# A change to a kernel

A Trainium2 kernel in Tile. Each change is traced through the code before it is run; then its result is given, and at the end why.

## The inputs

From the reference program:

~~~python
D_MODEL = 1024
BATCH = 1
SEQ = 256
DEPTH = 4
N_MIXERS = 3
N_RET = (DEPTH + 2) // 3
N_MOBA = (DEPTH + 1) // 3
N_DIFF = DEPTH // 3
RET_HEADS = 4
RET_DK = D_MODEL // RET_HEADS
RET_DV = 2 * RET_DK
RET_CHUNK = 128
ROPE_BASE = 10000.0
ATTN_HEADS = 16
HEAD_DIM = D_MODEL // ATTN_HEADS
MOBA_BLOCK = 256
MOBA_TOPK = 3
MOBA_Q_CHUNK = 16
DIFF_HEADS = ATTN_HEADS // 2
DIFF_V_DIM = 2 * HEAD_DIM
ATTN_Q_BLOCK = 128
REL_BUCKETS = 32
REL_MAX_EXACT = REL_BUCKETS // 2
REL_MAX_DISTANCE = 1024
D_FF = 4 * D_MODEL
EPS = 1e-6
NEG = -1e30
kernel_name = "hybrid_retention_moba_diffattn_trunk"
_drawn_inputs = setup_inputs
def setup_inputs(seed: int = 0) -> dict:
    key = jax.random.key(seed)
    ks = jax.random.split(key, 18)
    def nrm(k, shape, scale):
        return jax.random.normal(k, shape, jnp.float32) * scale
    D = D_MODEL
    ret_in = 2 * RET_HEADS * RET_DK + 2 * RET_HEADS * RET_DV
    return {
        "x": nrm(ks[0], (BATCH, SEQ, D), 1.0),
        "rel_bias": nrm(ks[1], (REL_BUCKETS, ATTN_HEADS), 0.5),
        "norm1": 1.0 + nrm(ks[2], (DEPTH, D), 0.02),
        "norm2": 1.0 + nrm(ks[3], (DEPTH, D), 0.02),
        "w_up": nrm(ks[4], (DEPTH, D, D_FF), D ** -0.5),
        "w_down": nrm(ks[5], (DEPTH, D_FF, D), D_FF ** -0.5),
        "ret_w_in": nrm(ks[6], (N_RET, D, ret_in), D ** -0.5),
        "ret_w_out": nrm(ks[7], (N_RET, RET_HEADS * RET_DV, D), (RET_HEADS * RET_DV) ** -0.5),
        "moba_w_in": nrm(ks[8], (N_MOBA, D, 3 * ATTN_HEADS * HEAD_DIM), D ** -0.5),
        "moba_q_norm": 1.0 + nrm(ks[9], (N_MOBA, HEAD_DIM), 0.02),
        "moba_k_norm": 1.0 + nrm(ks[10], (N_MOBA, HEAD_DIM), 0.02),
        "moba_w_out": nrm(ks[11], (N_MOBA, ATTN_HEADS * HEAD_DIM, D), (ATTN_HEADS * HEAD_DIM) ** -0.5),
        "diff_w_in": nrm(ks[12], (N_DIFF, D, 3 * ATTN_HEADS * HEAD_DIM), D ** -0.5),
        "diff_q_norm": 1.0 + nrm(ks[13], (N_DIFF, HEAD_DIM), 0.02),
        "diff_k_norm": 1.0 + nrm(ks[14], (N_DIFF, HEAD_DIM), 0.02),
        "diff_lambda": nrm(ks[15], (N_DIFF, 4, HEAD_DIM), 0.1),
        "diff_subln": 1.0 + nrm(ks[16], (N_DIFF, DIFF_V_DIM), 0.02),
        "diff_w_out": nrm(ks[17], (N_DIFF, DIFF_HEADS * DIFF_V_DIM, D), (DIFF_HEADS * DIFF_V_DIM) ** -0.5),
    }
def setup_inputs(seed=0):
    import zlib
    import numpy as np
    out = dict(_drawn_inputs(seed))
    spreads = {}
    factors = {'moba_q_norm': 8.0,
     'moba_k_norm': 8.0,
     'diff_q_norm': 8.0,
     'diff_k_norm': 8.0,
     'diff_subln': 8.0}
    for name, (base, spread) in spreads.items():
        noise = np.random.default_rng([zlib.crc32(name.encode()), seed]).standard_normal(out[name].shape)
        drawn = base * np.exp(spread * noise) if base else spread * noise
        out[name] = __import__('jax').numpy.asarray(drawn.astype(out[name].dtype))
    for name, factor in factors.items():
        out[name] = (out[name] * factor).astype(out[name].dtype)
    return out
~~~

## The kernel

This version passes the check below.

~~~python
import math
from contextlib import ExitStack
import numpy as np
import concourse.bass as bass
import concourse.tile as tile
from concourse import mybir
from concourse._compat import with_exitstack
F32 = mybir.dt.float32
F32R = mybir.dt.float32r
I32 = mybir.dt.int32
AF = mybir.ActivationFunctionType
OP = mybir.AluOpType
AX = mybir.AxisListType
P = 128
S = 256
D = 1024
DEPTH = 4
DFF = 4096
KC = D // P
RH, RDK, RDV = 4, 256, 512
AH, HD = 16, 64
NB_REL = 32
EPS = 1e-6
NEG = -1e30
GL = 384
ROWS = 96
@with_exitstack
def trunk(ctx, tc, x_in, rel_bias, norm1, norm2, w_up, w_down, ret_w_in, ret_w_out,
          moba_w_in, moba_q_norm, moba_k_norm, moba_w_out,
          diff_w_in, diff_q_norm, diff_k_norm, diff_lambda, diff_subln, diff_w_out,
          c_ident, c_rot, c_decay, c_bucket, c_mask, out):
    nc = tc.nc
    PE, ACT, DVE, POOL = nc.tensor, nc.scalar, nc.vector, nc.gpsimd
    PSUM = bass.MemoryType.PSUM
    const = ctx.enter_context(tc.tile_pool(name="const", bufs=1))
    wp = ctx.enter_context(tc.tile_pool(name="wp", bufs=1))
    mp = ctx.enter_context(tc.tile_pool(name="mp", bufs=1))
    pm = ctx.enter_context(tc.tile_pool(name="pm", bufs=4, space=PSUM))
    pa = ctx.enter_context(tc.tile_pool(name="pa", bufs=4, space=PSUM))
    dram = ctx.enter_context(tc.tile_pool(name="dram", bufs=1, space=bass.MemoryType.DRAM))
    ctx.enter_context(tc.manual_schedule())
    NRAW, NPC, LA = 3, 5, 4
    def mm_bank(name):
        return pm.tile([P, 512], F32, tag="mm", name=name)
    def aux_bank(name):
        return pa.tile([P, 512], F32, tag="aux", name=name)
    pending = []
    clock = [0, 0]
    def later(n, fn, *a):
        clock[1] += 1
        pending.append((clock[0] + n, clock[1], fn, a))
    def run_due():
        while True:
            due = sorted(p for p in pending if p[0] <= clock[0])
            if not due:
                return
            p = due[0]
            pending.remove(p)
            p[2](*p[3])
    def tick():
        clock[0] += 1
        run_due()
    specs = []
    def ap2(w, off, dims):
        return bass.AP(tensor=w.tensor, offset=w.offset + off, ap=dims)
    def spec_a(w, base, pitch, c0):
        specs.append((ap2(w, base + c0, [[pitch, P], [P * pitch, 8], [1, 256]]), 8, 256))
    def spec_b(w, base, pitch, c0):
        for kh in range(2):
            specs.append((ap2(w, base + kh * 512 * pitch + c0,
                              [[pitch, P], [P * pitch, 4], [1, 512]]), 4, 512))
    def spec_o(w, base, r0):
        specs.append((ap2(w, base + r0 * D, [[D, P], [P * D, 2], [1, D]]), 2, D))
    def spec_mlp(l):
        def up(s):
            spec_a(w_up, l * D * DFF, DFF, s * 256)
        def down(s):
            spec_o(w_down, l * DFF * D, s * 256)
        up(0)
        for s in range(16):
            if s + 1 < 16:
                up(s + 1)
            down(s)
    for l in range(DEPTH):
        j = l // 3
        if l % 3 == 0:
            pitch, base = 6144, j * D * 6144
            for h in range(RH):
                spec_a(ret_w_in, base, pitch, h * 256)
                spec_a(ret_w_in, base, pitch, 1024 + h * 256)
                spec_b(ret_w_in, base, pitch, 2048 + h * 512)
                spec_b(ret_w_in, base, pitch, 4096 + h * 512)
            for s in range(8):
                spec_o(ret_w_out, j * 2048 * D, s * 256)
        else:
            wi, wo = (moba_w_in, moba_w_out) if l % 3 == 1 else (diff_w_in, diff_w_out)
            for c in (0, 1024, 2048, 512, 1536, 2560):
                spec_b(wi, j * D * 3072, 3072, c)
            for s in range(4):
                spec_o(wo, j * D * D, s * 256)
        spec_mlp(l)
    raws, pieces = {}, {}
    nxt = [0, 0, 0]
    def load_raw():
        i = nxt[0]
        if i >= len(specs):
            return
        nxt[0] += 1
        src, a, b = specs[i]
        raws[i] = wp.tile([P, a, b], F32, tag="raw", name="raw", bufs=NRAW)
        nc.sync.dma_start(raws[i], src)
    def split_piece():
        i = nxt[1]
        r = i // 2
        if r >= len(specs):
            return
        nxt[1] += 1
        _, a, b = specs[r]
        half = raws[r][:, (i % 2) * (a // 2):(i % 2 + 1) * (a // 2), :]
        hi = wp.tile([P, a // 2, b], F32R, tag="hi", name="whi", bufs=NPC)
        lo = wp.tile([P, a // 2, b], F32R, tag="lo", name="wlo", bufs=NPC)
        ACT.activation(hi, half, AF.Copy)
        DVE.tensor_tensor(lo, half, hi.bitcast(F32), op=OP.subtract)
        pieces[i] = (hi, lo)
        if i % 2 == 1:
            load_raw()
    def advance():
        while nxt[1] <= nxt[2] + LA and nxt[1] // 2 < len(specs):
            split_piece()
    def take():
        p = pieces.pop(nxt[2])
        nxt[2] += 1
        return p
    ident = const.tile([P, P], F32, name="ident")
    ACT.dma_start(ident, c_ident)
    rows = mp.tile([P, P], F32, tag="pt", name="rows", bufs=6)
    DVE.memset(rows, 0.0)
    X = const.tile([P, 2, D], F32, name="X")
    xf = x_in.rearrange("b s d -> (b s) d")
    for t in range(2):
        nc.sync.dma_start(X[:, t, :], xf[t * P:(t + 1) * P, :])
    ACT.dma_start(rows[0:32, :], norm1.rearrange("l (c p) -> (l c) p", p=P))
    ACT.dma_start(rows[32:64, :], norm2.rearrange("l (c p) -> (l c) p", p=P))
    for i, w in enumerate((moba_q_norm, moba_k_norm, diff_q_norm, diff_k_norm)):
        for g in range(2):
            POOL.dma_start(rows[64 + i:65 + i, g * HD:(g + 1) * HD], w)
    POOL.dma_start(rows[68:69, :], diff_subln)
    for _ in range(NRAW):
        load_raw()
    rot = const.tile([P, 2, S], F32, name="rot")
    ACT.dma_start(rot, c_rot.rearrange("a p s -> p a s"))
    decay = const.tile([P, RH, S], F32, name="decay")
    ACT.dma_start(decay, c_decay.rearrange("h p s -> p h s"))
    rb = const.tile([NB_REL, AH], F32, name="rb")
    POOL.dma_start(rb, rel_bias)
    cos_b = rot[:, 0:1, :].to_broadcast([P, 2, S])
    sin_b = rot[:, 1:2, :].to_broadcast([P, 2, S])
    W = const.tile([P, P], F32, name="W")
    wps = aux_bank("wps")
    PE.transpose(wps[:, :P], rows, ident)
    DVE.tensor_copy(W, wps[:, :P])
    qsc = const.tile([P, 4], F32, name="qsc")
    lam_init = 0.8 - 0.6 * math.exp(-0.3 * 2)
    DVE.tensor_scalar(qsc[:, 0:1], W[:, 64:65], HD ** -0.5, None, op0=OP.mult)
    DVE.tensor_scalar(qsc[:, 1:2], W[:, 66:67], HD ** -0.5, None, op0=OP.mult)
    DVE.tensor_scalar(qsc[:, 2:3], W[:, 68:69], 1.0 - lam_init, None, op0=OP.mult)
    def wn(l, which, k):
        c = 32 * which + l * KC + k
        return W[:, c:c + 1]
    def small(name, shape):
        return mp.tile(shape, F32, tag="sm_" + name, name=name, bufs=3)
    def rsqrt(y, v, name):
        t = small(name + "_t", list(v.shape))
        DVE.tensor_scalar(y.bitcast(I32), v.bitcast(I32), -0.5, 1597463007.0, op0=OP.mult, op1=OP.add)
        for _ in range(3):
            DVE.tensor_tensor(t, y, y, op=OP.mult)
            DVE.scalar_tensor_tensor(t, t, -0.5, v, op0=OP.mult, op1=OP.mult)
            DVE.scalar_tensor_tensor(y, t, 1.5, y, op0=OP.add, op1=OP.mult)
    junk = const.tile([P, D], mybir.dt.bfloat16, name="junk")
    st = {}
    def norm_new():
        st["hi"] = mp.tile([P, KC, S], F32R, tag="xhi", name="xhi")
        st["lo"] = mp.tile([P, KC, S], F32R, tag="xlo", name="xlo")
    def norm_quarter(l, which, c, t):
        ps = aux_bank("xt")
        for i in range(4):
            k = c * 4 + i
            PE.transpose(ps[:, i * P:(i + 1) * P], X[:, t, k * P:(k + 1) * P], ident)
        for i in range(4):
            k = c * 4 + i
            hi = st["hi"][:, k, t * P:(t + 1) * P]
            src = ps[:, i * P:(i + 1) * P]
            ACT.activation(hi, src, AF.Copy, scale=wn(l, which, k))
            DVE.scalar_tensor_tensor(st["lo"][:, k, t * P:(t + 1) * P], src, wn(l, which, k),
                                     hi.bitcast(F32), op0=OP.mult, op1=OP.subtract)
    def rms(which):
        ss = small("ss", [P, 2])
        for t in range(2):
            ACT.activation(junk, X[:, t, :], AF.Square, accum_out=ss[:, t:t + 1])
        me = small("me", [P, 2])
        DVE.tensor_scalar(me, ss, 1.0 / D, EPS, op0=OP.mult, op1=OP.add)
        st["me"] = me
        r2 = small("r2", [P, 2])
        DVE.reciprocal(r2, me)
        st["r2"] = r2
        if which == 0:
            r = small("r", [P, 2])
            rsqrt(r, me, "r")
            st["r"] = r
    def passes(ps, ah, al, bh, bl, first, last):
        PE.matmul(ps, lhsT=ah, rhs=bh, start=first, stop=False, skip_group_check=True)
        PE.matmul(ps, lhsT=ah, rhs=bl, start=False, stop=False, skip_group_check=True)
        PE.matmul(ps, lhsT=al, rhs=bh, start=False, stop=last, skip_group_check=True)
    def mm_a(ps, half, first_of_phase=False):
        advance()
        hi, lo = take()
        for m in range(2):
            for kk in range(4):
                k = half * 4 + kk
                passes(ps[:, m * S:(m + 1) * S], hi[:, kk, m * P:(m + 1) * P], lo[:, kk, m * P:(m + 1) * P],
                       st["hi"][:, k, :], st["lo"][:, k, :],
                       half == 0 and m == 0 and kk == 0, half == 1 and m == 1 and kk == 3)
            if first_of_phase and m == 0:
                tick()
        tick()
    def mm_b(pst, q):
        advance()
        hi, lo = take()
        for kk in range(2):
            k = q * 2 + kk
            for t in range(2):
                tt = slice(t * P, (t + 1) * P)
                passes(pst[t], st["hi"][:, k, tt], st["lo"][:, k, tt], hi[:, kk, :], lo[:, kk, :],
                       q == 0 and kk == 0, q == 3 and kk == 1)
    QUARTERS = ((0, 0), (0, 1), (1, 0), (1, 1))
    def acc_new():
        st["acc"] = {q: mm_bank("acc") for q in QUARTERS}
    def mm_o(q, piece, src, first, last):
        c, t = q
        hi, lo = piece
        uh, ul = src
        tt = slice(t * P, (t + 1) * P)
        cc = slice(c * 512, (c + 1) * 512)
        passes(st["acc"][q], uh[:, tt], ul[:, tt], hi[:, 0, cc], lo[:, 0, cc], first, last)
    def out_piece(src, first):
        advance()
        pc = take()
        for q in QUARTERS:
            mm_o(q, pc, src, first, False)
        tick()
    def finish(srcs, r2, nxt_norm):
        advance()
        pcs = [take() for _ in srcs]
        if nxt_norm is not None:
            norm_new()
        for q in QUARTERS:
            for i, (pc, src) in enumerate(zip(pcs, srcs)):
                mm_o(q, pc, src, False, i == len(srcs) - 1)
            c, t = q
            xs = X[:, t, c * 512:(c + 1) * 512]
            ps = st["acc"][q]
            if r2 is None:
                DVE.tensor_tensor(xs, ps, xs, op=OP.add)
            else:
                DVE.scalar_tensor_tensor(xs, ps, r2[:, t:t + 1], xs, op0=OP.mult, op1=OP.add)
            if nxt_norm is None:
                nc.sync.dma_start(out.rearrange("b s d -> (b s) d")[t * P:(t + 1) * P, c * 512:(c + 1) * 512], xs)
            else:
                later(1, norm_quarter, nxt_norm[0], nxt_norm[1], c, t)
            if q != QUARTERS[-1]:
                tick()
        if nxt_norm is not None:
            later(4, rms, nxt_norm[1])
    def mlp(l):
        U = {}
        def act_u(s, ps):
            u = mp.tile([P, 512], F32, tag="t2k", name="u", bufs=4)
            ACT.activation(u, ps, AF.Relu)
            DVE.scalar_tensor_tensor(u, ps, 0.0, u, op0=OP.max, op1=OP.mult)
            uh = mp.tile([P, 2, S], F32R, tag="uh", name="uh", bufs=2)
            ul = mp.tile([P, 2, S], F32R, tag="ul", name="ul", bufs=2)
            uf = u.rearrange("p (m s) -> p m s", m=2)
            ACT.activation(uh, uf, AF.Copy)
            DVE.tensor_tensor(ul, uf, uh.bitcast(F32), op=OP.subtract)
            U[s] = [(uh[:, m, :], ul[:, m, :]) for m in range(2)]
        def up(s):
            ps = aux_bank("up")
            mm_a(ps, 0, s == 0)
            mm_a(ps, 1)
            act_u(s, ps)
        up(0)
        acc = False
        for s in range(16):
            if s + 1 < 16:
                up(s + 1)
            if not acc:
                acc_new()
                acc = True
            if s < 15:
                for m in range(2):
                    out_piece(U[s][m], s == 0 and m == 0)
                del U[s]
            else:
                finish(U[s], st["r2"], (l + 1, 0) if l + 1 < DEPTH else None)
    def retention(l):
        OT = {}
        def rotary(ps, dst):
            v = ps.rearrange("p (m s) -> p m s", m=2)
            a = mp.tile([P, 2, S], F32, tag="t2k", name="ra", bufs=4)
            b = mp.tile([P, 2, S], F32, tag="t2k", name="rb_", bufs=4)
            DVE.tensor_tensor(a, v, cos_b, op=OP.mult)
            DVE.tensor_tensor(b, v, sin_b, op=OP.mult)
            DVE.tensor_tensor(dst[:, 0, :], a[:, 0, :], b[:, 1, :], op=OP.subtract)
            DVE.tensor_tensor(dst[:, 1, :], b[:, 0, :], a[:, 1, :], op=OP.add)
        def scores(h, e):
            ps = aux_bank("s")
            qk = e["qk"]
            for jt, (o, n) in enumerate(((0, S), (P, P))):
                c0 = jt * S
                for c in range(2):
                    PE.matmul(ps[:, c0:c0 + n], lhsT=qk[:, 2 + c, jt * P:(jt + 1) * P],
                              rhs=qk[:, c, o:S], start=c == 0, stop=c == 1)
            s = mp.tile([P, GL], F32, tag="pt", name="s", bufs=6)
            for jt, n in ((0, S), (1, P)):
                c0 = jt * S
                DVE.scalar_tensor_tensor(s[:, c0:c0 + n], ps[:, c0:c0 + n], st["r2"][:, jt:jt + 1],
                                         decay[:, h, :n], op0=OP.mult, op1=OP.mult)
            e["s"] = s
        def av(h, e):
            s, v = e["s"], e["v"]
            o = [aux_bank("o") for _ in range(2)]
            PE.matmul(o[0], lhsT=s[:, 0:P], rhs=v[:, 0, :], start=True, stop=True)
            PE.matmul(o[1], lhsT=s[:, P:S], rhs=v[:, 0, :], start=True, stop=False)
            PE.matmul(o[1], lhsT=s[:, S:GL], rhs=v[:, 1, :], start=False, stop=True)
            so = small("so", [P, 2])
            for t in range(2):
                ACT.activation(junk[:, :512], o[t], AF.Square, accum_out=so[:, t:t + 1])
            m = small("om", [P, 2])
            DVE.tensor_tensor(m, so, st["r2"], op=OP.mult)
            DVE.tensor_scalar(m, m, 1.0 / RDV, EPS, op0=OP.mult, op1=OP.add)
            f = small("of", [P, 2])
            rsqrt(f, m, "of")
            DVE.tensor_tensor(f, f, st["r"], op=OP.mult)
            e["o"], e["f"] = o, f
        def gate(h, e, pst):
            g = mp.tile([P, 2, 512], F32, tag="p4k", name="g", bufs=6)
            for t in range(2):
                r = st["r"][:, t:t + 1]
                ACT.activation(g[:, t, :], pst[t], AF.Sigmoid, scale=r)
                DVE.scalar_tensor_tensor(g[:, t, :], pst[t], r, g[:, t, :], op0=OP.mult, op1=OP.mult)
            e["g"] = g
        def gated(h, e, t):
            go = mp.tile([P, 512], F32, tag="t2k", name="go", bufs=4)
            DVE.scalar_tensor_tensor(go, e["o"][t], e["f"][:, t:t + 1], e["g"][:, t, :],
                                     op0=OP.mult, op1=OP.mult)
            e["go", t] = go
        def to_feat(h, e, t):
            if h not in OT:
                OT[h] = (mp.tile([P, 4, S], F32R, tag="ot%d" % h, name="oh"),
                         mp.tile([P, 4, S], F32R, tag="ol%d" % h, name="ol"))
            ps = aux_bank("oT")
            for i in range(4):
                PE.transpose(ps[:, i * P:(i + 1) * P], e["go", t][:, i * P:(i + 1) * P], ident)
            v = ps.rearrange("p (i s) -> p i s", i=4)
            hi = OT[h][0][:, :, t * P:(t + 1) * P]
            lo = OT[h][1][:, :, t * P:(t + 1) * P]
            ACT.activation(hi, v, AF.Copy)
            DVE.tensor_tensor(lo, v, hi.bitcast(F32), op=OP.subtract)
        for h in range(RH):
            e = {}
            qk = mp.tile([P, 4, S], F32, tag="p4k", name="qk", bufs=6)
            e["qk"] = qk
            for w in range(2):
                ps = aux_bank("qk")
                mm_a(ps, 0, h == 0 and w == 0)
                mm_a(ps, 1)
                rotary(ps, qk[:, 2 * w:2 * w + 2, :])
            later(2, scores, h, e)
            for w in range(2):
                pst = [mm_bank("vg") for _ in range(2)]
                for q in range(4):
                    mm_b(pst, q)
                    tick()
                if w == 0:
                    v = mp.tile([P, 2, 512], F32, tag="p4k", name="v", bufs=6)
                    for t in range(2):
                        ACT.activation(v[:, t, :], pst[t], AF.Copy)
                    e["v"] = v
                    later(1, av, h, e)
                else:
                    gate(h, e, pst)
                    for t in range(2):
                        gated(h, e, t)
                        later(2, to_feat, h, e, t)
        acc_new()
        for c in range(14):
            h, i = divmod(c, 4)
            out_piece((OT[h][0][:, i, :], OT[h][1][:, i, :]), c == 0)
        finish([(OT[3][0][:, i, :], OT[3][1][:, i, :]) for i in (2, 3)], None, (l, 1))
    BT = {}
    def build_bias():
        g = dram.tile([AH, GL], F32, name="gd")
        bk = mp.tile([NB_REL, GL], F32, tag="pt", name="bk", bufs=6)
        POOL.dma_start(bk, c_bucket)
        msk = mp.tile([AH, GL], F32, tag="pt", name="msk", bufs=6)
        POOL.dma_start(msk, bass.AP(tensor=c_mask.tensor, offset=c_mask.offset, ap=[[0, AH], [1, GL]]))
        ps = aux_bank("gps")
        PE.matmul(ps[:AH, :GL], lhsT=rb, rhs=bk, start=True, stop=True)
        gs = mp.tile([AH, GL], F32, tag="pt", name="gs", bufs=6)
        DVE.tensor_tensor(gs, ps[:AH, :GL], msk, op=OP.add)
        POOL.dma_start(g, gs)
        for b in range(4):
            BT[b] = mp.tile([P, 4, S], F32, tag="ot%d" % b if b < 2 else "ol%d" % (b - 2), name="bt")
            POOL.dma_start(BT[b], bass.AP(tensor=g.tensor, offset=g.offset + b * 4 * GL,
                                          ap=[[1, P], [GL, 4], [1, S]]))
    def lambda_full():
        lam = mp.tile([P, 4, HD], F32, tag="pt", name="lam", bufs=6)
        POOL.dma_start(lam, bass.AP(tensor=diff_lambda.tensor, offset=diff_lambda.offset,
                                    ap=[[0, P], [HD, 4], [1, HD]]))
        d = small("ld", [P, 2])
        for i in range(2):
            DVE.scalar_tensor_tensor(junk[:, :HD], lam[:, 2 * i, :], 1.0, lam[:, 2 * i + 1, :],
                                     op0=OP.mult, op1=OP.mult, accum_out=d[:, i:i + 1])
        ACT.activation(d, d, AF.Exp)
        nl = const.tile([P, 1], F32, name="nl")
        DVE.tensor_tensor(nl, d[:, 1:2], d[:, 0:1], op=OP.subtract)
        DVE.tensor_scalar(nl, nl, -lam_init, None, op0=OP.add)
        st["nl"] = nl
    def attention(l):
        diff = l % 3 == 2
        if not BT:
            build_bias()
        QT = [mp.tile([P, 4, S], F32, tag="p4k", name="qT", bufs=6) for _ in range(2)]
        KZ = [mp.tile([P, 4, 2, S], F32, tag="kz%d" % b, name="kz") for b in range(2)]
        for b in range(2):
            POOL.memset(KZ[b][0:HD, :, 1, :], 0.0)
            POOL.memset(KZ[b][HD:P, :, 0, :], 0.0)
        V = [mp.tile([P, D], F32, tag="p4k", name="vt", bufs=6) for _ in range(2)]
        OT = [(mp.tile([P, 4, S], F32R, tag="ot%d" % (2 + b), name="oh"),
               mp.tile([P, 4, S], F32R, tag="ol%d" % (2 + b), name="ol")) for b in range(2)]
        if diff:
            lambda_full()
        qs = qsc[:, 1:2] if diff else qsc[:, 0:1]
        ks = W[:, 67:68] if diff else W[:, 65:66]
        PT, SM = {}, {}
        def qk_norm(b, isk, pst):
            ss = small("qss", [P, 2, 8])
            m = small("qm", [P, 2, 8])
            em = small("qem", [P, 2])
            DVE.tensor_scalar(em, st["me"], EPS, None, op0=OP.mult)
            for t in range(2):
                sq = mp.tile([P, 512], F32, tag="t2k", name="sq", bufs=4)
                ACT.activation(sq, pst[t], AF.Square)
                DVE.tensor_reduce(ss[:, t, :], sq.rearrange("p (h d) -> p h d", d=HD), axis=AX.X, op=OP.add)
            for t in range(2):
                DVE.tensor_scalar(m[:, t, :], ss[:, t, :], 1.0 / HD, em[:, t:t + 1], op0=OP.mult, op1=OP.add)
            f = small("qf", [P, 2, 8])
            rsqrt(f, m, "qf")
            qn = []
            for t in range(2):
                o = mp.tile([P, 512], F32, tag="t2k", name="qn", bufs=4)
                DVE.tensor_tensor(o.rearrange("p (h d) -> p h d", d=HD),
                                  pst[t].rearrange("p (h d) -> p h d", d=HD),
                                  f[:, t, :].unsqueeze(2).to_broadcast([P, 8, HD]), op=OP.mult)
                qn.append(o)
            later(2, qk_t, b, isk, qn)
        def qk_t(b, isk, qn):
            for t in range(2):
                ps = aux_bank("qkT")
                for i in range(4):
                    PE.transpose(ps[:, i * P:(i + 1) * P], qn[t][:, i * P:(i + 1) * P], ident)
                v = ps.rearrange("p (i s) -> p i s", i=4)
                tt = slice(t * P, (t + 1) * P)
                if isk:
                    ACT.activation(KZ[b][0:HD, :, 0, tt], v[0:HD], AF.Copy, scale=ks[0:HD])
                    DVE.tensor_scalar(KZ[b][HD:P, :, 1, tt], v[HD:P], ks[HD:P], None, op0=OP.mult)
                else:
                    ACT.activation(QT[b][:, :, tt], v, AF.Copy, scale=qs)
            if isk:
                for i in range(4):
                    later(1 + i, softmax, b, i)
        def softmax(b, i):
            p = b * 4 + i
            nm = small("nm", [P, 2, 2])
            sm = mp.tile([P, 2, 2], F32, tag="smx", name="sm", bufs=12)
            E = []
            for qt in range(2):
                n = (qt + 1) * P
                ps = aux_bank("sc").rearrange("p (h k) -> p h k", h=2)
                PE.matmul(ps[:, :, :n], lhsT=QT[b][:, i, qt * P:(qt + 1) * P], rhs=KZ[b][:, i, :, :n],
                          start=True, stop=True)
                e = mp.tile([P, 2, n], F32, tag="e%d" % qt, name="e", bufs=3)
                E.append(e)
                for hh in range(2):
                    h = 2 * p + hh
                    DVE.tensor_tensor_reduce(e[:, hh, :], ps[:, hh, :n], BT[h // 4][:, h % 4, n - 1::-1],
                                             -1.0, 3e38, OP.add, OP.min, accum_out=nm[:, qt, hh:hh + 1])
                    ACT.activation(e[:, hh, :], e[:, hh, :], AF.Exp, bias=nm[:, qt, hh:hh + 1], scale=-1.0,
                                   accum_out=sm[:, qt, hh:hh + 1])
            SM[p] = sm
            later(1, probs, p, E, sm)
        def probs(p, E, sm):
            rs = small("rs", [P, 2, 2])
            DVE.reciprocal(rs, sm)
            if diff:
                c = small("dc", [P, 2])
                DVE.scalar_tensor_tensor(c, sm[:, :, 0], st["nl"], rs[:, :, 1], op0=OP.mult, op1=OP.mult)
                for qt in range(2):
                    DVE.scalar_tensor_tensor(E[qt][:, 0, :], E[qt][:, 1, :], c[:, qt:qt + 1], E[qt][:, 0, :],
                                             op0=OP.mult, op1=OP.add)
            else:
                for qt in range(2):
                    for hh in range(2):
                        DVE.tensor_scalar(E[qt][:, hh, :], E[qt][:, hh, :], rs[:, qt, hh:hh + 1], None, op0=OP.mult)
            later(1, probs_t, p, E)
        def probs_t(p, E):
            PT[p] = []
            for hh in range(1 if diff else 2):
                ps = aux_bank("pT")
                PE.transpose(ps[:, 0:P], E[0][:, hh, :], ident)
                PE.transpose(ps[:, P:S], E[1][:, hh, 0:P], ident)
                PE.transpose(ps[:, S:GL], E[1][:, hh, P:S], ident)
                s = mp.tile([P, GL], F32, tag="pt", name="pT", bufs=6)
                if hh == 0:
                    ACT.activation(s, ps[:, :GL], AF.Copy)
                else:
                    DVE.tensor_copy(s, ps[:, :GL])
                PT[p].append(s)
            ready(p)
        avq = []
        vdone = set()
        def ready(p):
            avq.append(p)
            pump()
        def pump():
            while avq and avq[0] // 4 in vdone:
                p = avq.pop(0)
                later(1, av_diff if diff else av_moba, p)
        def av_moba(p):
            ps = aux_bank("oT")
            for kt in range(2):
                for hh in range(2):
                    c0 = (2 * p + hh) * HD
                    PE.matmul(ps[hh * HD:(hh + 1) * HD, kt * P:S], lhsT=V[kt][:, c0:c0 + HD],
                              rhs=PT[p][hh][:, kt * S:kt * P + S], start=kt == 0, stop=kt == 1,
                              skip_group_check=True)
            b, i = divmod(p, 4)
            hi, lo = OT[b][0][:, i, :], OT[b][1][:, i, :]
            ACT.activation(hi, ps[:, :S], AF.Copy)
            DVE.tensor_tensor(lo, ps[:, :S], hi.bitcast(F32), op=OP.subtract)
        def av_diff(p):
            ps = aux_bank("od")
            s = PT[p][0]
            vs = slice(p * P, (p + 1) * P)
            PE.matmul(ps[:, 0:P], lhsT=s[:, 0:P], rhs=V[0][:, vs], start=True, stop=True)
            PE.matmul(ps[:, P:S], lhsT=s[:, P:S], rhs=V[0][:, vs], start=True, stop=False)
            PE.matmul(ps[:, P:S], lhsT=s[:, S:GL], rhs=V[1][:, vs], start=False, stop=True)
            so = small("so", [P, 2])
            for qt in range(2):
                ACT.activation(junk[:, :P], ps[:, qt * P:(qt + 1) * P], AF.Square, accum_out=so[:, qt:qt + 1])
            s1 = SM[p][:, :, 0]
            m = small("om", [P, 2])
            DVE.scalar_tensor_tensor(m, s1, EPS, s1, op0=OP.mult, op1=OP.mult)
            DVE.scalar_tensor_tensor(m, so, 1.0 / P, m, op0=OP.mult, op1=OP.add)
            f = small("of", [P, 2])
            rsqrt(f, m, "of")
            on = mp.tile([P, 2, P], F32, tag="on", name="on", bufs=2)
            for qt in range(2):
                DVE.tensor_scalar(on[:, qt, :], ps[:, qt * P:(qt + 1) * P], f[:, qt:qt + 1], None, op0=OP.mult)
            later(1, od_t, p, on)
        def od_t(p, on):
            ps = aux_bank("oT")
            for qt in range(2):
                PE.transpose(ps[:, qt * P:(qt + 1) * P], on[:, qt, :], ident)
            b, i = divmod(p, 4)
            hi, lo = OT[b][0][:, i, :], OT[b][1][:, i, :]
            ACT.activation(hi, ps[:, :S], AF.Copy, scale=qsc[:, 2:3])
            DVE.scalar_tensor_tensor(lo, ps[:, :S], qsc[:, 2:3], hi.bitcast(F32), op0=OP.mult, op1=OP.subtract)
        for idx, (kind, b) in enumerate(((0, 0), (1, 0), (2, 0), (0, 1), (1, 1), (2, 1))):
            pst = [mm_bank("qkv") for _ in range(2)]
            for q in range(4):
                mm_b(pst, q)
                if q < 3:
                    tick()
            if kind < 2:
                qk_norm(b, kind, pst)
            else:
                for t in range(2):
                    ACT.activation(V[t][:, b * 512:(b + 1) * 512], pst[t], AF.Copy, scale=st["r"][:, t:t + 1])
                vdone.add(b)
                pump()
            tick()
        acc_new()
        srcs = [(OT[c // 4][0][:, c % 4, :], OT[c // 4][1][:, c % 4, :]) for c in range(8)]
        for c in range(6):
            out_piece(srcs[c], c == 0)
        finish(srcs[6:], None, (l, 1))
    norm_new()
    for c in range(2):
        for t in range(2):
            norm_quarter(0, 0, c, t)
    later(3, rms, 0)
    for l in range(DEPTH):
        if l % 3 == 0:
            retention(l)
        else:
            attention(l)
        mlp(l)
    assert not pending and not pieces, (pending, pieces)
_INS = ["x", "rel_bias", "norm1", "norm2", "w_up", "w_down", "ret_w_in", "ret_w_out",
        "moba_w_in", "moba_q_norm", "moba_k_norm", "moba_w_out",
        "diff_w_in", "diff_q_norm", "diff_k_norm", "diff_lambda", "diff_subln", "diff_w_out"]
def _consts():
    f = np.float32
    ident = np.eye(P, dtype=f)
    inv = f(10000.0) ** (-np.arange(0, RDK, 2, dtype=f) / f(RDK))
    ang = (np.arange(S, dtype=f)[None, :] * inv[:, None]).astype(f)
    rot = np.stack([np.cos(ang), np.sin(ang)]).astype(f)
    rel = np.arange(S)[None, :] - np.arange(P)[:, None]
    lg = np.log(f(1.0) - f(2.0) ** (f(-5.0) - np.arange(RH, dtype=f))).astype(np.float64)
    decay = np.where(rel[None] >= 0, np.exp(np.maximum(rel, 0)[None] * lg[:, None, None]), 0.0) * RDK ** -0.5
    dist = np.arange(GL) - 127
    n = np.maximum(dist, 0)
    nf = np.maximum(n, 1).astype(f)
    large = 16 + (np.log(nf / f(16)) / f(math.log(64.0)) * f(16)).astype(np.int32)
    bkt = np.where(n < 16, n, np.minimum(large, NB_REL - 1))
    onehot = ((np.arange(NB_REL)[:, None] == bkt[None]) & (dist >= 0)[None]).astype(f)
    mask = np.where(dist >= 0, 0.0, NEG).astype(f)[None]
    return {"c_ident": ident, "c_rot": rot, "c_decay": decay.astype(f), "c_bucket": onehot, "c_mask": mask}
def kernel(**inputs):
    import concourse.bacc as _bacc
    from concourse.bass_utils import run_bass_kernel_spmd as _run
    nc = _bacc.Bacc("TRN2", target_bir_lowering=False, num_devices=1)
    arrays, args = {}, []
    given = [(n, inputs[n]) for n in _INS] + list(_consts().items())
    for name, a in given:
        a = np.ascontiguousarray(a)
        arrays[f"in_{name}_dram"] = a
        args.append(nc.dram_tensor(f"in_{name}_dram", a.shape, mybir.dt.from_np(a.dtype), kind="ExternalInput").ap())
    args.append(nc.dram_tensor("out_0_dram", (1, S, D), F32, kind="ExternalOutput").ap())
    with tile.TileContext(nc) as tc:
        trunk(tc, *args)
    r = _run(nc, [arrays], core_ids=[0])
    return r.results[0]["out_0_dram"]
~~~

## The check

Each version is built for the chip and then run in the instruction-level simulator with its race detector on. The run must end, and the outputs must be finite and agree with the reference within bounds. A version can fail by a data race, a semaphore race, a deadlock, NaN or inf, wrong values, a read of memory that it has not written, or a refusal by the build. The simulator fills memory that was never written with NaN and refuses most reads of bytes that still belong to an earlier tile. Tile gives a tile its slot at its first write; tiles of one tag take their slots in the order in which the code first writes them, while other ready work may be reordered; a deadlock over slots is found when the kernel is built.

## Change 1, to the kernel above

~~~diff
--- before.py
+++ after.py
@@ -28,7 +28,7 @@
 def trunk(ctx, tc, x_in, rel_bias, norm1, norm2, w_up, w_down, ret_w_in, ret_w_out,
           moba_w_in, moba_q_norm, moba_k_norm, moba_w_out,
           diff_w_in, diff_q_norm, diff_k_norm, diff_lambda, diff_subln, diff_w_out,
-          c_ident, c_rot, c_decay, c_bucket, c_mask, out):
+          c_ident, c_rd, c_bucket, c_mask, out):
     nc = tc.nc
     PE, ACT, DVE, POOL = nc.tensor, nc.scalar, nc.vector, nc.gpsimd
     PSUM = bass.MemoryType.PSUM
@@ -39,7 +39,7 @@
     pa = ctx.enter_context(tc.tile_pool(name="pa", bufs=4, space=PSUM))
     dram = ctx.enter_context(tc.tile_pool(name="dram", bufs=1, space=bass.MemoryType.DRAM))
     ctx.enter_context(tc.manual_schedule())
-    NRAW, NPC, LA = 3, 5, 4
+    NRAW, NPC, LA = 3, 6, 5
     def mm_bank(name):
         return pm.tile([P, 512], F32, tag="mm", name=name)
     def aux_bank(name):
@@ -94,7 +94,7 @@
                 spec_o(ret_w_out, j * 2048 * D, s * 256)
         else:
             wi, wo = (moba_w_in, moba_w_out) if l % 3 == 1 else (diff_w_in, diff_w_out)
-            for c in (0, 1024, 2048, 512, 1536, 2560):
+            for c in (0, 1024, 512, 1536, 2048, 2560):
                 spec_b(wi, j * D * 3072, 3072, c)
             for s in range(4):
                 spec_o(wo, j * D * D, s * 256)
@@ -132,38 +132,40 @@
         nxt[2] += 1
         return p
     ident = const.tile([P, P], F32, name="ident")
-    ACT.dma_start(ident, c_ident)
-    rows = mp.tile([P, P], F32, tag="pt", name="rows", bufs=6)
-    DVE.memset(rows, 0.0)
+    rows = mp.tile([HD, P], F32, tag="t2k", name="rows", bufs=4)
     X = const.tile([P, 2, D], F32, name="X")
     xf = x_in.rearrange("b s d -> (b s) d")
+    ACT.dma_start(ident, c_ident)
+    nc.sync.dma_start(X[:, 0, 0:512], xf[0:P, 0:512])
+    ACT.dma_start(rows[0:32, :], norm1.rearrange("l (c p) -> (l c) p", p=P))
+    nc.sync.dma_start(X[:, 1, 0:512], xf[P:S, 0:512])
+    ACT.dma_start(rows[32:64, :], norm2.rearrange("l (c p) -> (l c) p", p=P))
+    load_raw()
     for t in range(2):
-        nc.sync.dma_start(X[:, t, :], xf[t * P:(t + 1) * P, :])
-    ACT.dma_start(rows[0:32, :], norm1.rearrange("l (c p) -> (l c) p", p=P))
-    ACT.dma_start(rows[32:64, :], norm2.rearrange("l (c p) -> (l c) p", p=P))
+        nc.sync.dma_start(X[:, t, 512:D], xf[t * P:(t + 1) * P, 512:D])
+    for _ in range(1, NRAW):
+        load_raw()
+    rb = const.tile([NB_REL, AH], F32, name="rb")
+    POOL.dma_start(rb, rel_bias)
+    rows2 = mp.tile([8, P], F32, tag="t2k", name="rows2", bufs=4)
+    POOL.memset(rows2, 0.0)
     for i, w in enumerate((moba_q_norm, moba_k_norm, diff_q_norm, diff_k_norm)):
         for g in range(2):
-            POOL.dma_start(rows[64 + i:65 + i, g * HD:(g + 1) * HD], w)
-    POOL.dma_start(rows[68:69, :], diff_subln)
-    for _ in range(NRAW):
-        load_raw()
-    rot = const.tile([P, 2, S], F32, name="rot")
-    ACT.dma_start(rot, c_rot.rearrange("a p s -> p a s"))
-    decay = const.tile([P, RH, S], F32, name="decay")
-    ACT.dma_start(decay, c_decay.rearrange("h p s -> p h s"))
-    rb = const.tile([NB_REL, AH], F32, name="rb")
-    POOL.dma_start(rb, rel_bias)
-    cos_b = rot[:, 0:1, :].to_broadcast([P, 2, S])
-    sin_b = rot[:, 1:2, :].to_broadcast([P, 2, S])
-    W = const.tile([P, P], F32, name="W")
+            POOL.dma_start(rows2[i:i + 1, g * HD:(g + 1) * HD], w)
+    POOL.dma_start(rows2[4:5, :], diff_subln)
+    W = const.tile([P, HD + 8], F32, name="W")
     wps = aux_bank("wps")
-    PE.transpose(wps[:, :P], rows, ident)
-    DVE.tensor_copy(W, wps[:, :P])
+    PE.transpose(wps[:, :HD], rows, ident[:HD, :HD])
+    DVE.tensor_copy(W[:, :HD], wps[:, :HD])
     qsc = const.tile([P, 4], F32, name="qsc")
     lam_init = 0.8 - 0.6 * math.exp(-0.3 * 2)
-    DVE.tensor_scalar(qsc[:, 0:1], W[:, 64:65], HD ** -0.5, None, op0=OP.mult)
-    DVE.tensor_scalar(qsc[:, 1:2], W[:, 66:67], HD ** -0.5, None, op0=OP.mult)
-    DVE.tensor_scalar(qsc[:, 2:3], W[:, 68:69], 1.0 - lam_init, None, op0=OP.mult)
+    def head_weights():
+        wps2 = aux_bank("wps2")
+        PE.transpose(wps2[:, :8], rows2, ident[:8, :8])
+        DVE.tensor_copy(W[:, HD:HD + 8], wps2[:, :8])
+        DVE.tensor_scalar(qsc[:, 0:1], W[:, 64:65], HD ** -0.5, None, op0=OP.mult)
+        DVE.tensor_scalar(qsc[:, 1:2], W[:, 66:67], HD ** -0.5, None, op0=OP.mult)
+        DVE.tensor_scalar(qsc[:, 2:3], W[:, 68:69], 1.0 - lam_init, None, op0=OP.mult)
     def wn(l, which, k):
         c = 32 * which + l * KC + k
         return W[:, c:c + 1]
@@ -182,17 +184,19 @@
         st["hi"] = mp.tile([P, KC, S], F32R, tag="xhi", name="xhi")
         st["lo"] = mp.tile([P, KC, S], F32R, tag="xlo", name="xlo")
     def norm_quarter(l, which, c, t):
-        ps = aux_bank("xt")
-        for i in range(4):
-            k = c * 4 + i
-            PE.transpose(ps[:, i * P:(i + 1) * P], X[:, t, k * P:(k + 1) * P], ident)
-        for i in range(4):
-            k = c * 4 + i
-            hi = st["hi"][:, k, t * P:(t + 1) * P]
-            src = ps[:, i * P:(i + 1) * P]
-            ACT.activation(hi, src, AF.Copy, scale=wn(l, which, k))
-            DVE.scalar_tensor_tensor(st["lo"][:, k, t * P:(t + 1) * P], src, wn(l, which, k),
-                                     hi.bitcast(F32), op0=OP.mult, op1=OP.subtract)
+        tt = slice(t * P, (t + 1) * P)
+        for pair in range(2):
+            ps = aux_bank("xt")
+            for i in range(2):
+                k = c * 4 + pair * 2 + i
+                PE.transpose(ps[:, i * P:(i + 1) * P], X[:, t, k * P:(k + 1) * P], ident)
+            for i in range(2):
+                k = c * 4 + pair * 2 + i
+                ACT.activation(st["hi"][:, k, tt], ps[:, i * P:(i + 1) * P], AF.Copy, scale=wn(l, which, k))
+            for i in range(2):
+                k = c * 4 + pair * 2 + i
+                DVE.scalar_tensor_tensor(st["lo"][:, k, tt], ps[:, i * P:(i + 1) * P], wn(l, which, k),
+                                         st["hi"][:, k, tt].bitcast(F32), op0=OP.mult, op1=OP.subtract)
     def rms(which):
         ss = small("ss", [P, 2])
         for t in range(2):
@@ -220,10 +224,10 @@
                 passes(ps[:, m * S:(m + 1) * S], hi[:, kk, m * P:(m + 1) * P], lo[:, kk, m * P:(m + 1) * P],
                        st["hi"][:, k, :], st["lo"][:, k, :],
                        half == 0 and m == 0 and kk == 0, half == 1 and m == 1 and kk == 3)
-            if first_of_phase and m == 0:
-                tick()
+                if first_of_phase and m == 0 and kk == 1:
+                    tick()
         tick()
-    def mm_b(pst, q):
+    def mm_b(pst, q, first_of_phase=False):
         advance()
         hi, lo = take()
         for kk in range(2):
@@ -232,6 +236,8 @@
                 tt = slice(t * P, (t + 1) * P)
                 passes(pst[t], st["hi"][:, k, tt], st["lo"][:, k, tt], hi[:, kk, :], lo[:, kk, :],
                        q == 0 and kk == 0, q == 3 and kk == 1)
+            if first_of_phase and kk == 0:
+                tick()
     QUARTERS = ((0, 0), (0, 1), (1, 0), (1, 1))
     def acc_new():
         st["acc"] = {q: mm_bank("acc") for q in QUARTERS}
@@ -249,7 +255,6 @@
             mm_o(q, pc, src, first, False)
         tick()
     def finish(srcs, r2, nxt_norm):
-        advance()
         pcs = [take() for _ in srcs]
         if nxt_norm is not None:
             norm_new()
@@ -277,8 +282,8 @@
             u = mp.tile([P, 512], F32, tag="t2k", name="u", bufs=4)
             ACT.activation(u, ps, AF.Relu)
             DVE.scalar_tensor_tensor(u, ps, 0.0, u, op0=OP.max, op1=OP.mult)
-            uh = mp.tile([P, 2, S], F32R, tag="uh", name="uh", bufs=2)
-            ul = mp.tile([P, 2, S], F32R, tag="ul", name="ul", bufs=2)
+            uu = mp.tile([P, 4, S], F32R, tag="p4k", name="uu", bufs=6)
+            uh, ul = uu[:, 0:2, :], uu[:, 2:4, :]
             uf = u.rearrange("p (m s) -> p m s", m=2)
             ACT.activation(uh, uf, AF.Copy)
             DVE.tensor_tensor(ul, uf, uh.bitcast(F32), op=OP.subtract)
@@ -296,14 +301,20 @@
             if not acc:
                 acc_new()
                 acc = True
-            if s < 15:
+            if s < 14:
                 for m in range(2):
                     out_piece(U[s][m], s == 0 and m == 0)
                 del U[s]
+            elif s == 14:
+                out_piece(U[s][0], False)
             else:
-                finish(U[s], st["r2"], (l + 1, 0) if l + 1 < DEPTH else None)
+                finish([U[14][1]] + U[15], st["r2"], (l + 1, 0) if l + 1 < DEPTH else None)
     def retention(l):
         OT = {}
+        kd = mp.tile([P, 8, S], F32, tag="kd", name="kd")
+        ACT.dma_start(kd[:, 0:6, :], c_rd.rearrange("a p s -> p a s"))
+        cos_b = kd[:, 0:1, :].to_broadcast([P, 2, S])
+        sin_b = kd[:, 1:2, :].to_broadcast([P, 2, S])
         def rotary(ps, dst):
             v = ps.rearrange("p (m s) -> p m s", m=2)
             a = mp.tile([P, 2, S], F32, tag="t2k", name="ra", bufs=4)
@@ -320,11 +331,11 @@
                 for c in range(2):
                     PE.matmul(ps[:, c0:c0 + n], lhsT=qk[:, 2 + c, jt * P:(jt + 1) * P],
                               rhs=qk[:, c, o:S], start=c == 0, stop=c == 1)
-            s = mp.tile([P, GL], F32, tag="pt", name="s", bufs=6)
+            s = mp.tile([P, GL], F32, tag="pe", name="s", bufs=9)
             for jt, n in ((0, S), (1, P)):
                 c0 = jt * S
                 DVE.scalar_tensor_tensor(s[:, c0:c0 + n], ps[:, c0:c0 + n], st["r2"][:, jt:jt + 1],
-                                         decay[:, h, :n], op0=OP.mult, op1=OP.mult)
+                                         kd[:, 2 + h, :n], op0=OP.mult, op1=OP.mult)
             e["s"] = s
         def av(h, e):
             s, v = e["s"], e["v"]
@@ -393,20 +404,20 @@
                         gated(h, e, t)
                         later(2, to_feat, h, e, t)
         acc_new()
-        for c in range(14):
+        for c in range(13):
             h, i = divmod(c, 4)
             out_piece((OT[h][0][:, i, :], OT[h][1][:, i, :]), c == 0)
-        finish([(OT[3][0][:, i, :], OT[3][1][:, i, :]) for i in (2, 3)], None, (l, 1))
+        finish([(OT[3][0][:, i, :], OT[3][1][:, i, :]) for i in (1, 2, 3)], None, (l, 1))
     BT = {}
     def build_bias():
         g = dram.tile([AH, GL], F32, name="gd")
-        bk = mp.tile([NB_REL, GL], F32, tag="pt", name="bk", bufs=6)
+        bk = mp.tile([NB_REL, GL], F32, tag="pe", name="bk", bufs=9)
         POOL.dma_start(bk, c_bucket)
-        msk = mp.tile([AH, GL], F32, tag="pt", name="msk", bufs=6)
+        msk = mp.tile([AH, GL], F32, tag="pe", name="msk", bufs=9)
         POOL.dma_start(msk, bass.AP(tensor=c_mask.tensor, offset=c_mask.offset, ap=[[0, AH], [1, GL]]))
         ps = aux_bank("gps")
         PE.matmul(ps[:AH, :GL], lhsT=rb, rhs=bk, start=True, stop=True)
-        gs = mp.tile([AH, GL], F32, tag="pt", name="gs", bufs=6)
+        gs = mp.tile([AH, GL], F32, tag="pe", name="gs", bufs=9)
         DVE.tensor_tensor(gs, ps[:AH, :GL], msk, op=OP.add)
         POOL.dma_start(g, gs)
         for b in range(4):
@@ -414,7 +425,7 @@
             POOL.dma_start(BT[b], bass.AP(tensor=g.tensor, offset=g.offset + b * 4 * GL,
                                           ap=[[1, P], [GL, 4], [1, S]]))
     def lambda_full():
-        lam = mp.tile([P, 4, HD], F32, tag="pt", name="lam", bufs=6)
+        lam = mp.tile([P, 4, HD], F32, tag="pe", name="lam", bufs=9)
         POOL.dma_start(lam, bass.AP(tensor=diff_lambda.tensor, offset=diff_lambda.offset,
                                     ap=[[0, P], [HD, 4], [1, HD]]))
         d = small("ld", [P, 2])
@@ -431,10 +442,15 @@
         if not BT:
             build_bias()
         QT = [mp.tile([P, 4, S], F32, tag="p4k", name="qT", bufs=6) for _ in range(2)]
-        KZ = [mp.tile([P, 4, 2, S], F32, tag="kz%d" % b, name="kz") for b in range(2)]
-        for b in range(2):
-            POOL.memset(KZ[b][0:HD, :, 1, :], 0.0)
-            POOL.memset(KZ[b][HD:P, :, 0, :], 0.0)
+        KZ = {}
+        if "kz" not in st:
+            st["kz"] = mp.tile([P, 4, 2, S], F32, tag="kd", name="kz")
+            POOL.memset(st["kz"][0:HD, :, 1, :], 0.0)
+            POOL.memset(st["kz"][HD:P, :, 0, :], 0.0)
+        KZ[0] = KZ[1] = st["kz"]
+        t0 = clock[0]
+        def at(tk, fn, *a):
+            later(max(t0 + 1 + tk - clock[0], 0), fn, *a)
         V = [mp.tile([P, D], F32, tag="p4k", name="vt", bufs=6) for _ in range(2)]
         OT = [(mp.tile([P, 4, S], F32R, tag="ot%d" % (2 + b), name="oh"),
                mp.tile([P, 4, S], F32R, tag="ol%d" % (2 + b), name="ol")) for b in range(2)]
@@ -443,6 +459,7 @@
         qs = qsc[:, 1:2] if diff else qsc[:, 0:1]
         ks = W[:, 67:68] if diff else W[:, 65:66]
         PT, SM = {}, {}
+        SM0, AV0 = (13, 20), (20, 24)
         def qk_norm(b, isk, pst):
             ss = small("qss", [P, 2, 8])
             m = small("qm", [P, 2, 8])
@@ -463,7 +480,7 @@
                                   pst[t].rearrange("p (h d) -> p h d", d=HD),
                                   f[:, t, :].unsqueeze(2).to_broadcast([P, 8, HD]), op=OP.mult)
                 qn.append(o)
-            later(2, qk_t, b, isk, qn)
+            later(3, qk_t, b, isk, qn)
         def qk_t(b, isk, qn):
             for t in range(2):
                 ps = aux_bank("qkT")
@@ -478,19 +495,19 @@
                     ACT.activation(QT[b][:, :, tt], v, AF.Copy, scale=qs)
             if isk:
                 for i in range(4):
-                    later(1 + i, softmax, b, i)
+                    at(SM0[b] + i, softmax, b, i)
         def softmax(b, i):
             p = b * 4 + i
             nm = small("nm", [P, 2, 2])
             sm = mp.tile([P, 2, 2], F32, tag="smx", name="sm", bufs=12)
-            E = []
+            ee = mp.tile([P, 2 * GL], F32, tag="pe", name="e", bufs=9)
+            E = [ee[:, 0:S].rearrange("p (h k) -> p h k", h=2), ee[:, S:].rearrange("p (h k) -> p h k", h=2)]
             for qt in range(2):
                 n = (qt + 1) * P
                 ps = aux_bank("sc").rearrange("p (h k) -> p h k", h=2)
                 PE.matmul(ps[:, :, :n], lhsT=QT[b][:, i, qt * P:(qt + 1) * P], rhs=KZ[b][:, i, :, :n],
                           start=True, stop=True)
-                e = mp.tile([P, 2, n], F32, tag="e%d" % qt, name="e", bufs=3)
-                E.append(e)
+                e = E[qt]
                 for hh in range(2):
                     h = 2 * p + hh
                     DVE.tensor_tensor_reduce(e[:, hh, :], ps[:, hh, :n], BT[h // 4][:, h % 4, n - 1::-1],
@@ -515,27 +532,19 @@
             later(1, probs_t, p, E)
         def probs_t(p, E):
             PT[p] = []
+            pp = mp.tile([P, 2, GL], F32, tag="pe", name="pT", bufs=9)
             for hh in range(1 if diff else 2):
                 ps = aux_bank("pT")
                 PE.transpose(ps[:, 0:P], E[0][:, hh, :], ident)
                 PE.transpose(ps[:, P:S], E[1][:, hh, 0:P], ident)
                 PE.transpose(ps[:, S:GL], E[1][:, hh, P:S], ident)
-                s = mp.tile([P, GL], F32, tag="pt", name="pT", bufs=6)
+                s = pp[:, hh, :]
                 if hh == 0:
                     ACT.activation(s, ps[:, :GL], AF.Copy)
                 else:
                     DVE.tensor_copy(s, ps[:, :GL])
                 PT[p].append(s)
-            ready(p)
-        avq = []
-        vdone = set()
-        def ready(p):
-            avq.append(p)
-            pump()
-        def pump():
-            while avq and avq[0] // 4 in vdone:
-                p = avq.pop(0)
-                later(1, av_diff if diff else av_moba, p)
+            at(AV0[p // 4] + p % 4, av_diff if diff else av_moba, p)
         def av_moba(p):
             ps = aux_bank("oT")
             for kt in range(2):
@@ -567,7 +576,7 @@
             on = mp.tile([P, 2, P], F32, tag="on", name="on", bufs=2)
             for qt in range(2):
                 DVE.tensor_scalar(on[:, qt, :], ps[:, qt * P:(qt + 1) * P], f[:, qt:qt + 1], None, op0=OP.mult)
-            later(1, od_t, p, on)
+            later(2, od_t, p, on)
         def od_t(p, on):
             ps = aux_bank("oT")
             for qt in range(2):
@@ -576,10 +585,10 @@
             hi, lo = OT[b][0][:, i, :], OT[b][1][:, i, :]
             ACT.activation(hi, ps[:, :S], AF.Copy, scale=qsc[:, 2:3])
             DVE.scalar_tensor_tensor(lo, ps[:, :S], qsc[:, 2:3], hi.bitcast(F32), op0=OP.mult, op1=OP.subtract)
-        for idx, (kind, b) in enumerate(((0, 0), (1, 0), (2, 0), (0, 1), (1, 1), (2, 1))):
+        for idx, (kind, b) in enumerate(((0, 0), (1, 0), (0, 1), (1, 1), (2, 0), (2, 1))):
             pst = [mm_bank("qkv") for _ in range(2)]
             for q in range(4):
-                mm_b(pst, q)
+                mm_b(pst, q, idx == 0 and q == 0)
                 if q < 3:
                     tick()
             if kind < 2:
@@ -587,19 +596,18 @@
             else:
                 for t in range(2):
                     ACT.activation(V[t][:, b * 512:(b + 1) * 512], pst[t], AF.Copy, scale=st["r"][:, t:t + 1])
-                vdone.add(b)
-                pump()
             tick()
         acc_new()
         srcs = [(OT[c // 4][0][:, c % 4, :], OT[c // 4][1][:, c % 4, :]) for c in range(8)]
-        for c in range(6):
+        for c in range(5):
             out_piece(srcs[c], c == 0)
-        finish(srcs[6:], None, (l, 1))
+        finish(srcs[5:], None, (l, 1))
     norm_new()
     for c in range(2):
         for t in range(2):
             norm_quarter(0, 0, c, t)
     later(3, rms, 0)
+    later(10, head_weights)
     for l in range(DEPTH):
         if l % 3 == 0:
             retention(l)
@@ -626,7 +634,7 @@
     bkt = np.where(n < 16, n, np.minimum(large, NB_REL - 1))
     onehot = ((np.arange(NB_REL)[:, None] == bkt[None]) & (dist >= 0)[None]).astype(f)
     mask = np.where(dist >= 0, 0.0, NEG).astype(f)[None]
-    return {"c_ident": ident, "c_rot": rot, "c_decay": decay.astype(f), "c_bucket": onehot, "c_mask": mask}
+    return {"c_ident": ident, "c_rd": np.concatenate([rot, decay.astype(f)]), "c_bucket": onehot, "c_mask": mask}
 def kernel(**inputs):
     import concourse.bacc as _bacc
     from concourse.bass_utils import run_bass_kernel_spmd as _run
~~~

### Trace

1. The hunks in order.
 - Signature, `_consts`: `c_rot` and `c_decay` become `c_rd`, 6x128x256.
 - `NPC, LA` go from 5, 4 to 6, 5. The attention specs become Q0, K0, Q1, K1, V0, V1.
 - Prologue: X loads in halves; `rows` is [64,128] and `rows2` [8,128], both in tag `t2k` (4 slots); W is [128,72]; `head_weights` runs at tick 10.
 - `norm_quarter` uses two aux banks of two transposes each. Ticks move inside `mm_a` and `mm_b`. `finish` loses `advance()` and takes 3 pieces.
 - MLP: `uu` in `p4k`. Retention: `kd` [128,8,256].
 - `pe` (9 slots of 3072 B) replaces `pt`, `e0`, `e1`. One `kz` shares tag `kd` and serves both halves.
 - Attention runs at fixed ticks; `od_t` goes from 1 to 2 ticks later.

2. Constants. `np.concatenate([rot, decay.astype(f)])` gives slices 0 and 1 for cos and sin, 2..5 for decay. The reads are `kd[:, 0:1, :]`, `kd[:, 1:2, :]`, `kd[:, 2 + h, :n]`. The DMA writes `kd[:, 0:6, :]`; slices 6 and 7 are never read. This agrees.

3. Weight rows. Both halves of `rows` are written by DMA before `PE.transpose(wps[:, :HD], rows, ident[:HD, :HD])`. `rows2` is zeroed, then rows 0..4 are filled, so rows 5..7 are defined. Its transpose puts q/k weights in W columns 64..67 and the subnorm in 68, the columns read later. `wn` reads at most column 63. `qsc` is first read in attention, far after tick 10.

4. Does `rows2` starve `t2k`? It holds one slot until tick 10. Rotary needs two slots, at clocks 3 and 5, and `rows` is already consumed, so three are available from the free pool. The `go` tiles come at the end of head 0's gate phase: `mm_b` ticks 6..9 for V, 10..13 for the gate, so `head_weights` has run by then.

5. Pieces. With nxt[2]=n, `while nxt[1] <= nxt[2] + LA` leaves n..n+5 split: six pieces, six slots. After the last `out_piece` takes n, `finish` takes n+1..n+3, all split. The next advance needs n+6..n+9, reusing slots of n..n+3, whose matmuls are already in the code. Counts: retention 13+3=16, attention 5+3=8, MLP down 2x14+1+3=32. `[U[14][1]] + U[15]` matches the weight order: second half of slice 14, then slice 15. At the end the index bound N-4+5 covers N-1.

6. Ticks at a phase start. The `finish` calls leave quarter (1,1) due one tick later. `mm_a` fires its tick after kk=1 of m=0; k=4..7 is first needed in half 1. `mm_b` fires after kk=0 of q=0; k=4 is first needed at q=2. Both are safe. `rms` is due t0+4, and attention now reaches t0+4 before `qk_norm`, so `st["me"]` is current.

7. Attention clock, relative to t0. idx 0 ends at +5 (its `qk_norm` at +4, `qk_t` +7). K0: norm +8, `qk_t` +11. Q1: norm +12, `qk_t` +15. K1: norm +16, `qk_t` +19. V0 is written at +20, V1 at +24. Softmax 0..3 run at +14..+17, and 4..7 at +21..+24. Shared `kz`: softmax 3 reads it at +17, K1 overwrites it at +19, softmax 4 reads at +21. Every reader of K0 precedes the overwrite in code order, and Tile tracks the write-after-read. The zero halves are never overwritten, so they also hold in layer 2. Layer 3's `kd` takes the slot after the last `kz` read.

8. Consumers. Probability transposes come two ticks after softmax: +16..+19 and +23..+26. AV runs at +21..+24 and +25..+28, after V0 (+20) and V1 (+24). For diff the `od_t` calls run at +23..+30. `out_piece` c is emitted at clock +25+c; c=4 needs p=4, ready at +27. `finish` starts at +30 after the tick that runs `od_t(7)`. No stale OT read.

9. `pe` slots: around +23 live tiles are pp2, pp3, pp4, ee4, ee5, ee6, with at most one more, below 9. E[0] is columns 0..255, E[1] 256..767, matching 2x128 and 2x256. In diff the second half of `pp` is unwritten and unread. `t2k` for `qn`: written at +4, freed at +7, next norm at +8, so the three-tick delay fits. `p4k`: QT and V need four of six; MLP needs at most three.

10. `on` has `bufs=2`. Does the longer delay make three live? At +23 the due entries sort by sequence. `av_diff(2)` was queued at +18 by `probs_t(2)`, while `od_t(0)` was queued at +21. So `av_diff(2)` is written first, with on(0) and on(1) unread: on(2) waits for a release by code that stands later. The same holds at +24 for on(3) against `od_t(1)`. From +25 `od_t(2)` was queued before `av_diff(4)`, so the excess ends.

11. Is that wait a cycle? The first write of on(2) is VectorE's. Its release needs only the two PE transposes of `od_t(0)`. PE's stream at +23 is: matmuls of `av_diff(2)` (one aux bank), the two score matmuls of softmax 6 (two banks), then `od_t(0)` (a fourth). Aux has four banks. Those of +22 (od for p=1, scores of softmax 5) are drained by instructions standing ahead of the on(2) write. So PE reaches the transposes without needing anything behind the blocked write; on(0) is released and VectorE continues. At +24 the demand is again four banks, here in the order sc, sc, od, oT, with the pT and oT banks of +23 drained earlier. Slots are given at first write and other ready work can proceed, so no cycle follows. A builder that required a release to stand earlier in code order would refuse this; `manual_schedule` internals are not printed.

12. PSUM. ACT and VectorE both read the `xt` bank; Tile orders two engines in one bank. In `mm_a` the mid-group transposes go to other banks, so the accumulation group's written-bits survive; the Trainium skill's PSUM page confines a clear to the bank written.

13. Space, change only: `wp` gains 2x4096=8192. `mp` loses `pt` 9216, `e` 9216, `uh`/`ul` 8192 and `kz` 16384, and gains `pe` 27648 and `kd` 8192, a net loss of 7168. `const` loses 6144 plus 224. Total shrinks by 5344 B, so the fit holds.

14. Operands. `uu` slices are F32R views with the same strides as before; `U[14]` stays alive beside `U[15]`, within six `p4k` slots. The partition starts of `kz` memsets and K writes are 0 and 64. Reversed bias reads are unchanged.

15. Weighing. No wrong value or unordered access was found. The riskiest new access is the third `on` tile; `PE.transpose(ps[:, qt * P:(qt + 1) * P], on[:, qt, :], ident)` in `od_t(0)` closes it, since PE can reach it with the fourth aux bank. A slot deadlock there is the only substantial remaining doubt. The forecast is a pass.

Verdict before the run: it passes the check (chance of passing: 64 in 100).

### Result

The version passed the check.

## Why change 1 passed

A near version read memory that it had not written, or went out of bounds:

~~~text
RuntimeError: Attempt to read data for sbuf tensor vt_3532 (id: 463) accessed memory that's potentially conflicting with
  - uu_3107 (line 285, id: 411)
~~~

From that version to this one:

~~~diff
--- before.py
+++ after.py
@@ -451,5 +451,5 @@
         t0 = clock[0]
         def at(tk, fn, *a):
-            later(max(t0 + tk - clock[0], 0), fn, *a)
+            later(max(t0 + 1 + tk - clock[0], 0), fn, *a)
         V = [mp.tile([P, D], F32, tag="p4k", name="vt", bufs=6) for _ in range(2)]
         OT = [(mp.tile([P, 4, S], F32R, tag="ot%d" % (2 + b), name="oh"),
~~~

The easiest place to break is the first attention-value product, which now fires at a fixed tick in place of the removed `vdone`/`pump` gate. In attention, idx 0 adds one extra tick, so idx 4 reaches clock t0+20 after its q=2 tick, runs q=3, and only then issues `ACT.activation(V[t][:, b * 512:(b + 1) * 512], ...)`. The next `tick()` makes t0+21. With `later(max(t0 + 1 + tk - clock[0], 0), fn, *a)` and `AV0 = (20, 24)`, `av_moba(0)` is due at t0+21, after that write. The product for p=4, the first that reads the columns V1 writes, is due at t0+25, after V1 is written at t0+24.

The near version lacked the `+ 1`, so `av_moba(0)` came due at t0+20 and was issued inside the tick before V was written. Its matmul read `V[0]` before the tile's first write. The message fits: `vt_3532` conflicts with `uu_3107`, both in tag `p4k`, so the bytes still belonged to an MLP `uu` tile.

The deciding rule comes from the code's tick order together with the message's refusal of bytes of an earlier tile.

On a chip. No chip run of this version is shown, and a pass in the simulator leaves that open.

The trace in hindsight. The forecast was right. Steps 7 and 8 decided it: V0 at +20 with AV from +21, V1 at +24 with AV from +25, recounted and correct. Step 15 ranked the third `on` tile as riskiest, while the near run shows that the closer margin was the single tick between the V write and AV.

Step 11 rested on unprinted `manual_schedule` internals. The pass settles that this build accepts a third `on` tile written before `od_t(0)` in code order and that no slot deadlock arises. Step 13's net reduction of 5344 B recounts correctly.

To carry over. When a readiness gate is replaced by fixed ticks, count the consumer's due tick against the clock at which the producer is issued, including whether due work runs inside the tick before that write.
